# A change to a kernel

A Trainium2 kernel in raw Bass. Each change is traced through the code before it is run; then its result is given, and at the end why.

## The inputs

From the reference program:

~~~python
D_MODEL = 1024
BATCH = 1
SEQ = 512
DEPTH = 2
MIX_WIDTH = D_MODEL
POOL_WIDTH = MIX_WIDTH // 4
POOL_WINDOWS = (2, 4, 8, 16)
POOL_GROUPS = len(POOL_WINDOWS)
POOL_GROUP_DIM = POOL_WIDTH // POOL_GROUPS
HEAD_DIM = 64
ATTN_WIDTH = MIX_WIDTH - POOL_WIDTH
N_HEADS = ATTN_WIDTH // HEAD_DIM
DILATED_PATTERNS = ((128, 1), (512, 4), (2048, 16))
ROPE_THETA = 500000.0
ROPE_DIM = HEAD_DIM // 4
D_FF = 2816
IN_PROJ_WIDTH = POOL_WIDTH + 3 * ATTN_WIDTH
NORM_EPS = 1e-6
MASK_VALUE = -1e30
DEPTH_2 = 1
D_MIX = D_MODEL
D_A = D_MIX // 2
D_B = D_MIX - D_A
H_A = D_A // HEAD_DIM
H_B = D_B // HEAD_DIM
N_KV = 2
GQA = H_B // N_KV
D_KV = N_KV * HEAD_DIM
CHUNK = 128
CMP_BLOCK = 32
CMP_STRIDE = 16
CMP_HIDDEN = 256
SEL_BLOCK = 64
N_SELECT = 16
WINDOW = 512
Q_BLOCK = 128
N_GATES = 3
D_IN = 2 * D_A + D_B + 6 * D_KV + N_GATES * H_B
D_FF_2 = int(math.ceil(8 * D_MODEL / 3 / 256)) * 256
EPS = 1e-6
NEG = -1e30
FORCE = 1e4
_first_inputs = second_inputs
def setup_inputs(seed=0):
    out = dict(first_inputs(seed))
    for name, value in second_inputs(seed + 1).items():
        if name != "x":
            out[name + "_2"] = value
    return out
def setup_inputs(seed=0):
    import zlib
    import numpy as np
    out = dict(_drawn_inputs(seed))
    spreads = {}
    factors = {}
    for name, (base, spread) in spreads.items():
        noise = np.random.default_rng([zlib.crc32(name.encode()), seed]).standard_normal(out[name].shape)
        drawn = base * np.exp(spread * noise) if base else spread * noise
        out[name] = __import__('jax').numpy.asarray(drawn.astype(out[name].dtype))
    for name, factor in factors.items():
        out[name] = (out[name] * factor).astype(out[name].dtype)
    return out
~~~

## The kernel

This version passes the check below. Parts that the changes do not touch are left out, as marked.

~~~python
from contextlib import ExitStack
import numpy as np
import concourse.bass as bass
from concourse import mybir
F32 = mybir.dt.float32
F32R = mybir.dt.float32r
I32 = mybir.dt.int32
ALU = mybir.AluOpType
ACT = mybir.ActivationFunctionType
P = 128
T = 512
D = 1024
KT = D // P
DEPTH = 2
DFF = 2816
FT = DFF // P
NQ = T // P
HD = 64
EPS = 1e-6
SCALE = HD ** -0.5
NEG = -1e30
POOL_W = 256
PAIRS = 6
WINDOWS = (2, 4, 8, 16)
PAD = 8
POOL_OPS = 4 + 10
NKV = 2
NCMP = (T - 32) // 16 + 1
CH = 256
NGATE = 24
SLABS = 16
U_FFN = 3 * FT
U_PROJ = 2 + 3 * PAIRS
U_OUT = KT
U_LAYER = 2 * U_FFN + U_PROJ + U_OUT
U_PROJ2 = 18
U_BLOCK2 = DEPTH * U_LAYER
U_ALL = U_BLOCK2 + U_PROJ2 + U_OUT + U_FFN
ORDER2 = [12, 13, 4, 5, 6, 7, 0, 1, 2, 3, 14, 16, 15, 17, 8, 9, 10, 11]
HEAD_ORDER = np.r_[0:8, 16:40, 8:16, 40:64]
ROPE_READS = 5
LAG2 = 3
TILES2 = (3, 0, 2, 1)
def shape_constants():
    p = np.arange(P)[:, None]
    c = np.arange(T + 384)[None, :]
    d = c - 384 - p
    count = (np.abs(d) <= 64) * 1 + ((d % 4 == 0) & (np.abs(d) <= 256)) + (d % 16 == 0)
    band = np.where(count > 0, np.log(np.maximum(count, 1)) / SCALE, NEG)
    tri = np.where(c[:, :T] - 384 <= p, 0.0, NEG)
    tq = (np.arange(NQ)[None, :, None] * P + np.arange(P)[:, None, None])
    seen = (16 * np.arange(NCMP)[None, None, :] + 31) <= tq
    pos = np.arange(T)
    inv = np.zeros((P, 2, T))
    for g, w in enumerate(WINDOWS):
        lo = np.maximum(pos - w // 2, 0)
        hi = np.minimum(pos + w - 1 - w // 2, T - 1)
        inv[64 * (g % 2):64 * (g % 2) + 64, g // 2, :] = 1.0 / (hi - lo + 1)
    dim = np.tile(HEAD_ORDER, 2)
    freq = np.where(dim < 16, np.float32(500000.0) ** (-(2 * (dim % 8)).astype(np.float32) / np.float32(16)), 0.0)
    cols = np.stack([freq, dim < 16, dim >= 16, (dim < 8) * 1.0 - ((dim >= 8) & (dim < 16))], 1)
    out = {
        "c_band": band, "c_tri": tri, "c_cmpbias": np.where(seen, 0.0, NEG), "c_cmpseen": seen,
        "c_ident": np.eye(P), "c_ones": np.ones((P, P)), "c_invcount": inv,
        "c_causal": p <= np.arange(P)[None, :], "c_rope": cols,
    }
    return {k: np.ascontiguousarray(v.astype(np.float32)) for k, v in out.items()}
def build(nc, d):
    ctx = ExitStack()
    with ctx:
        def sem(name):
            return ctx.enter_context(nc.semaphore(name))
        def sb(name, shape, dt=F32, at=ctx):
            return at.enter_context(nc.sbuf_tensor(name, shape, dt))
        parts = ExitStack()
        xh = sb("xh", [P, KT, T], F32R, at=parts)
        xl = sb("xl", [P, KT, T], F32R, at=parts)
        parts.close()
        sc2 = sb("sc2", [P, 4, 2, T])
        pt2 = sb("pt2", [P, 2, 2, T])
        vst = sb("vst", [P, 2, NQ, HD])
        parts_rest = sb("parts_rest", [P, 3, T])
        x = sb("x", [P, KT, T])
        raw = sb("raw", [P, 2, 2, 8 * P])
        wh = sb("wh", [P, 2, 8, P], F32R)
        wl = sb("wl", [P, 2, 8, P], F32R)
        sq = sb("sq", [P, 4, T])
        rstd = sb("rstd", [P, T])
        ident = sb("ident", [P, P])
        ones = sb("ones", [P, P])
        gains = sb("gains", [P, DEPTH, 3, KT])
        gains2 = sb("gains2", [P, 4, KT])
        gain = sb("gain", [P, 3, KT])
        block1 = ExitStack()
        cos = sb("cos", [P, T], at=block1)
        sin = sb("sin", [P, T], at=block1)
        band = sb("band", [P, T + 384], at=block1)
        invcount = sb("invcount", [P, 2, T], at=block1)
        ropecol = sb("ropecol", [P, 4], at=block1)
        poolw = sb("poolw", [P, DEPTH, 2, HD], at=block1)
        poolscale = sb("poolscale", [P, DEPTH, 2], at=block1)
        poolw_now = sb("poolw_now", [P, 2, HD], at=block1)
        poolscale_now = sb("poolscale_now", [P, 2], at=block1)
        mix1 = ExitStack()
        posi = sb("posi", [P, T], I32, at=mix1)
        cosr = sb("cosr", [P, T], at=mix1)
# ... lines 107 to 136 left out
        bsb = sb("bsb", [P, 4, P], at=mix2)
        causal = sb("causal", [P, P], at=mix2)
        tri = sb("tri", [P, T], at=mix2)
        cmpbias = sb("cmpbias", [P, NQ, NCMP], at=mix2)
        cmpseen = sb("cmpseen", [P, NQ, NCMP], at=mix2)
        wg = sb("wg", [P, KT, NGATE], at=mix2)
        wgh = sb("wgh", [P, KT, NGATE], F32R, at=mix2)
        wgl = sb("wgl", [P, KT, NGATE], F32R, at=mix2)
        gateb = sb("gateb", [NGATE, 1], at=mix2)
        gates = sb("gates", [P, NQ, NGATE], at=mix2)
        vec2 = sb("vec2", [P, 3, 4], at=mix2)
        poscol = sb("poscol", [P, 2, SLABS], at=mix2)
        w2k = sb("w2k", [P, 2, P], at=mix2)
        w2v = sb("w2v", [P, 2, HD], at=mix2)
        kdup = sb("kdup", [P, 2, NKV, T], at=mix2)
        vall = sb("vall", [P, 2, NQ, P], at=mix2)
        qall = sb("qall", [P, 4, T], at=mix2)
        oall = sb("oall", [P, 4, T], at=mix2)
        kcall = sb("kcall", [P, NKV, NCMP + 1], at=mix2)
        vcall = sb("vcall", [P, NKV, HD], at=mix2)
        rstd2 = sb("rstd2", [P, T], at=mix2)
        comp = ExitStack()
        gv = sb("gv", [P, 4, T], at=comp)
        gvtok = sb("gvtok", [P, 4, NQ, P], at=comp)
        wst = sb("wst", [P, 8, P], at=comp)
        vs2 = sb("vs2", [P, 2, T], at=comp)
        def svt(t):
            return shifted[:, t % 2, :].rearrange("p (c n) -> p c n", c=NQ)
        w1 = sb("w1", [P, SLABS, CH], at=comp)
        shifted = sb("shifted", [P, NKV, T], at=comp)
        blk = sb("blk", [P, 2, SLABS, NKV * NCMP], at=comp)
        hidt = sb("hidt", [P, 2, CH], at=comp)
        hid = sb("hid", [P, 2, 2, NKV * NCMP], at=comp)
        comp.close()
        attn2 = ExitStack()
        mh2 = sb("mh2", [P, KT, T], F32R, at=attn2)
        ml2 = sb("ml2", [P, KT, T], F32R, at=attn2)
        qs2 = sb("qs2", [P, 4, T], F32R, at=attn2)
        kh2 = sb("kh2", [P, 2, T], F32R, at=attn2)
        kl2 = sb("kl2", [P, 2, T], F32R, at=attn2)
        kch = sb("kch", [P, NCMP + 1], F32R, at=attn2)
        kcl = sb("kcl", [P, NCMP + 1], F32R, at=attn2)
        vcst = sb("vcst", [P, HD], at=attn2)
        gst = sb("gst", [P, NQ, 3, 4], at=attn2)
        scc = sb("scc", [P, NQ, NCMP], at=attn2)
        ptc = sb("ptc", [P, 2, T], at=attn2)
        smax2 = sb("smax2", [P, 2, 2], at=attn2)
        sneg2 = sb("sneg2", [P, 2, 2], at=attn2)
        sden2 = sb("sden2", [P, 2, 2], at=attn2)
        srec2 = sb("srec2", [P, 2, 2], at=attn2)
        coef2 = sb("coef2", [P, 2, 2], at=attn2)
        cmax = sb("cmax", [P, NQ], at=attn2)
        cden = sb("cden", [P, NQ], at=attn2)
        attn2.close()
        mix2.close()
        B = [ctx.enter_context(nc.psum_tensor(f"bank{i}", [P, T], F32)) for i in range(8)]
        raw_in = [sem("raw_in0"), sem("raw_in1")]
        x_in = [sem("x_in0"), sem("x_in1")]
        gains_in = sem("gains_in")
        const_in = sem("const_in")
        const2_in = sem("const2_in")
        pos_in = sem("pos_in")
        w1k_in = sem("w1k_in")
        w1v_in = sem("w1v_in")
        out_done = sem("out_done")
        split_begun = sem("split_begun")
        hi_split = sem("hi_split")
        split_done = sem("split_done")
        unit_used = sem("unit_used")
        x_done = sem("x_done")
        sq_done = sem("sq_done")
        sq_used = sem("sq_used")
        ss_done = sem("ss_done")
        xh_done = sem("xh_done")
        xl_done = sem("xl_done")
        mean_done = sem("mean_done")
        root_done = sem("root_done")
        rstd_done = sem("rstd_done")
        layer_set = sem("layer_set")
        gu_evac = sem("gu_evac")
        silu_done = sem("silu_done")
        act_part = sem("act_part")
        act_done = sem("act_done")
        acc_done = sem("acc_done")
        trig = sem("trig")
        trig_act = sem("trig_act")
        tables_done = sem("tables_done")
        pool_step = sem("pool_step")
        pool_evac = sem("pool_evac")
        proj_read = sem("proj_read")
        qk_hi = sem("qk_hi")
        qk_lo = sem("qk_lo")
        v_evac = sem("v_evac")
        rope_a = sem("rope_a")
        rope_done = sem("rope_done")
        vt_done = sem("vt_done")
        vtok_done = sem("vtok_done")
        s_done = sem("s_done")
        dve_turn = sem("dve_turn")
        t_done = sem("t_done")
        neg_done = sem("neg_done")
        exp_done = sem("exp_done")
        rec_done = sem("rec_done")
        otok_done = sem("otok_done")
        ot_done = sem("ot_done")
        tr_done = sem("tr_done")
        pte_done = sem("pte_done")
        pv_done = sem("pv_done")
        poolmm_done = sem("poolmm_done")
        out_turn = sem("out_turn")
        pe_turn = sem("pe_turn")
        mh_done = sem("mh_done")
        ml_done = sem("ml_done")
        evac2 = sem("evac2")
        half2 = sem("half2")
        gelu_in = sem("gelu_in")
        gelu_done = sem("gelu_done")
        sq2_done = sem("sq2_done")
        ss2_done = sem("ss2_done")
        mean2 = sem("mean2")
        root2 = sem("root2")
        rstd2_done = sem("rstd2_done")
        wg_part = sem("wg_part")
        wg_done = sem("wg_done")
        gate_mm = sem("gate_mm")
        gate_a = sem("gate_a")
        gate_b = sem("gate_b")
        gate_tr = sem("gate_tr")
        gates_done = sem("gates_done")
# ... lines 266 to 284 left out
        ml2_done = sem("ml2_done")
        stage_open = sem("stage_open")
        staged = sem("staged")
        s2_done = sem("s2_done")
        turn2 = sem("turn2")
        t2_done = sem("t2_done")
        neg2_done = sem("neg2_done")
        exp2_done = sem("exp2_done")
        rec2_done = sem("rec2_done")
        coef2_done = sem("coef2_done")
        p2_done = sem("p2_done")
        cs_done = sem("cs_done")
        ct_step = sem("ct_step")
        ct_done = sem("ct_done")
        ce_done = sem("ce_done")
        cn_step = sem("cn_step")
        cp_done = sem("cp_done")
        ctr_done = sem("ctr_done")
        cpt_done = sem("cpt_done")
        tr2_done = sem("tr2_done")
        pte2_done = sem("pte2_done")
        pv2_done = sem("pv2_done")
        hi2_done = sem("hi2_done")
        lo2_done = sem("lo2_done")
        o2_done = sem("o2_done")
        fin_done = sem("fin_done")
        N_CONST = 5
        N_CONST2 = 14
        STAGED = 4
        LOW_PARTS = 7
        LAYER_COPIES = 3
        block = ctx.enter_context(nc.Block())
        @block.sync
        def _(sp):
            sp.dma_start(posi[:, :], d["positions"].to_broadcast([P, T])).then_inc(pos_in, 16)
            sp.dma_start(ropecol[:, :], d["c_rope"]).then_inc(pos_in, 16)
            sp.dma_start(x[:, 0:4, :], d["x"][:, 0:4, :]).then_inc(x_in[0], 16)
            def load_pair(pair, e, first):
                if not first:
                    sp.wait_ge(split_done, pair * 2 - 2)
                sp.dma_start(raw[:, e, :, :], d["stream"][pair]).then_inc(raw_in[e], 16)
            load_pair(0, 0, True)
            sp.dma_start(x[:, 4:8, :], d["x"][:, 4:8, :]).then_inc(x_in[1], 16)
            load_pair(1, 1, True)
            with sp.Fori(1, U_BLOCK2 // 4 + 1) as i:
                for e in range(2):
                    load_pair(i * 2 + e, e, False)
            sp.wait_ge(x_done, 8 * 8)
            for dst, name in ((wst, "ws_2"), (causal, "c_causal"), (tri, "c_tri"), (cmpbias, "c_cmpbias"),
                              (cmpseen, "c_cmpseen"), (wg, "wg_2"), (gateb, "gate_b_2"), (vec2, "vec_2"),
                              (poscol, "pos_2"), (w2v, "w2v_2")):
                sp.dma_start(dst[tuple([slice(None)] * len(dst.shape))], d[name]).then_inc(const2_in, 16)
            for half in range(2):
                sp.dma_start(w2k[:, :, HD * half:HD * half + HD], d["w2k_2"]).then_inc(const2_in, 16)
                sp.dma_start(bsb[HD * half:HD * half + HD, :, :],
                             d["bs_2"][half:half + 1].to_broadcast([HD, 4, P])).then_inc(const2_in, 16)
            sp.dma_start(w1[:, :, :], d["w1k_2"]).then_inc(w1k_in, 16)
            for e in range(2):
                load_pair((U_BLOCK2 // 4 + 1) * 2 + e, e, False)
            sp.wait_ge(hid_mm, 1)
            sp.dma_start(w1[:, :, :], d["w1v_2"]).then_inc(w1v_in, 16)
            with sp.Fori(U_BLOCK2 // 4 + 2, U_ALL // 4) as i:
                for e in range(2):
                    load_pair(i * 2 + e, e, False)
            sp.wait_ge(fin_done, KT)
            sp.dma_start(d["out"], x[:, :, :]).then_inc(out_done, 16)
            sp.wait_ge(out_done, 16)
        @block.gpsimd
        def _(pool):
            with pool.Fori(0, U_ALL // 4) as i:
                for e in range(2):
                    for h in range(2):
                        u = i * 4 + (2 * e + h)
                        if h == 0:
                            pool.wait_ge(raw_in[e], i * 16 + 16)
                        pool.wait_ge(unit_used, u + 1)
                        nc.gpsimd.nop().then_inc(split_begun, 1)
                        src = raw[:, e, h, :].rearrange("p (k n) -> p k n", k=8)
                        nc.gpsimd.tensor_scalar(wh[:, h, :, :], src, 1.0, 1.0, ALU.mult, ALU.mult)\
                            .then_inc(hi_split, 1)
                        pool.wait_ge(hi_split, u + 1)
                        nc.gpsimd.tensor_tensor(wl[:, h, :, :], src, wh[:, h, :, :].bitcast(F32),
                                                ALU.subtract).then_inc(split_done, 1)
        @block.tensor
        def _(pe):
            pe.nop().then_inc(unit_used, 2)
            pe.nop().then_inc(tr_done, 4)
            pe.nop().then_inc(pv_done, 2)
            pe.nop().then_inc(tr2_done, 4)
            pe.nop().then_inc(pv2_done, 2)
            pe.nop().then_inc(ctr_done, 1)
            def split_product(bank, slot, k, rh, rl, start, stop):
                mm = nc.tensor.matmul(bank, wh[:, slot, k, :], rh, start=start, stop=False)
                mm = nc.tensor.matmul(bank, wh[:, slot, k, :], rl, start=False, stop=False)
                return nc.tensor.matmul(bank, wl[:, slot, k, :], rh, start=False, stop=stop)
            def square_sum(prep, m, bank):
                pe.wait_ge(sq_done, prep * 8 + (m + 1))
                nc.tensor.matmul(bank[:, :], ones[:, :], sq[:, m % 4, :], start=(m == 0), stop=(m == KT - 1))\
                    .then_inc(sq_used, 1)
            def sum_of_sums(prep, bank):
                pe.wait_ge(const_in, 16 * N_CONST)
                pe.wait_ge(sq_used, prep * 8 + 12)
                nc.tensor.matmul(bank[:, :], ones[:, :], rstd[:, :], start=True, stop=True).then_inc(ss_done, 1)
            def first_unit(ready, u, bank):
                pe.wait_ge(split_done, u + 1)
                for k in range(KT):
                    pe.wait_ge(xl_done, ready * 8 + (k + 1))
                    mm = split_product(bank[:, :], 0, k, xh[:, k, :], xl[:, k, :], k == 0, k == KT - 1)
                mm.then_inc(unit_used, 1)
            def unit_blocks(u, slot, bank, ks, hi=xh, lo=xl):
                for k in ks:
                    if k == 0:
                        pe.wait_ge(split_done, u + 1)
                    mm = split_product(bank[:, :], slot, k, hi[:, k, :], lo[:, k, :], k == 0, k == KT - 1)
                if ks[-1] == KT - 1:
                    mm.then_inc(unit_used, 1)
            def feed_forward(n, prep, ready, u0):
                first_unit(ready, u0, B[0])
                for j in range(1, 4):
                    unit_blocks(u0 + j, j % 2, B[j], range(KT))
                    if j == 1:
                        sum_of_sums(prep, B[7])
                with pe.Fori(1, FT // 2) as i:
                    for j in range(4):
                        pe.wait_ge(gu_evac, i * 4 + (n * 2 * FT + (j - 3)))
                        unit_blocks(i * 4 + (u0 + j), j % 2, B[j], range(KT))
                def down(f, f0, at, first, last):
                    h, lo = acth[:, at, :], actl[:, at, :]
                    if not isinstance(at, int):
                        h, lo = h.rearrange("p a t -> p (a t)"), lo.rearrange("p a t -> p (a t)")
                    pe.wait_ge(act_done, f + 1 + n * FT)
# ... lines 416 to 422 left out
                    mm.then_inc(unit_used, 1)
                down(0, 0, 0, True, False)
                down(1, 1, 1, False, False)
                with pe.Fori(1, FT // 2 - 1) as i:
                    for e in range(2):
                        down(i * 2 + e, e, bass.ds(i * 2 + e, 1), False, False)
                down(FT - 2, 0, FT - 2, False, False)
                down(FT - 1, 1, FT - 1, False, True)
            def mixer1(l):
                u0 = l * U_LAYER + U_FFN
# ... lines 433 to 437 left out
                def turn_back(pair):
                    pe.wait_ge(otok_done, pair + 2)
                    for i in range(NQ):
                        tr = nc.tensor.transpose(B[6][:, i * P:(i + 1) * P],
                                                 otok[:, 2 * i:2 * i + 2, :].rearrange("p h d -> p (h d)"), ident[:, :])
                    tr.then_inc(ot_done, 1)
                def pair_steps(j, e, more):
# ... lines 445 to 449 left out
                    def fill(count):
                        for n, k in [work.pop(0) for _ in range(count if more else 0)]:
                            if k == 0:
                                pe.wait_ge(proj_read, l * U_PROJ + j * 3 + (4 + n))
                            unit_blocks(u + n, (slot + n) % 2, B[(slot + n) % 2], [k])
                    def scores(s):
                        a, i = s // 4, P * (s % 4)
                        h = HD * a
                        if s == 0:
                            pe.wait_ge(qk_lo, pair * 4 + 4)
                        pe.wait_ge(t_done, step0 + (s + 1))
                        nc.tensor.matmul(B[(5, 2)[s % 2]][:, :], qs[:, e, a, i:i + P], ks[:, e, a, :],
                                         start=True, stop=False)
                        nc.tensor.matmul(B[(5, 2)[s % 2]][:, :], qs[h:h + HD, e, a, i:i + P], kl[h:h + HD, e, :],
                                         start=False, stop=True).then_inc(s_done, 1)
                    def turn(s):
                        pe.wait_ge(exp_done, step0 + (s + 1))
                        pe.wait_ge(pte_done, step0 + (s + 1))
                        for kt in range(NQ):
                            tr = nc.tensor.transpose(B[(3, 4)[s % 2]][:, kt * P:(kt + 1) * P],
                                                     sc[:, s % 4, kt * P:(kt + 1) * P], ident[:, :])
                        tr.then_inc(tr_done, 1)
                    def values(s):
                        a, i = s // 4, s % 4
                        if s == 0:
                            pe.wait_ge(vtok_done, pair + 1)
                            pe.wait_ge(otok_done, pair + 1)
                        pe.wait_ge(pte_done, step0 + (s + 3))
                        c = HD * (2 * i + a)
                        for kt in range(NQ):
                            mm = nc.tensor.matmul(B[7][:, c:c + HD], pt[:, s % 2, kt * P:(kt + 1) * P],
                                                  vtok[:, e, kt, HD * a:HD * (a + 1)],
                                                  start=(kt == 0), stop=(kt == NQ - 1))
                        mm.then_inc(pv_done, 1)
                    for s in range(8):
                        scores(s)
                        fill((3, 3, 3, 2, 2, 2, 1, 1)[s])
                        if s == 1:
                            pe.wait_ge(v_evac, pair + 1)
                            pe.wait_ge(ml_done, l * 8 + j + 1)
                            for kt in range(NQ):
                                tr = nc.tensor.transpose(B[6][:, kt * P:(kt + 1) * P],
                                                         vraw[:, kt * P:(kt + 1) * P], ident[:, :])
                            tr.then_inc(vt_done, 1)
                        if s in (2, 4) and not more:
                            t = s // 2 - 1
                            pe.wait_ge(pool_step, (l + 1) * POOL_OPS)
                            pe.wait_ge(proj_read, (l + 1) * U_PROJ)
                            pe.nop().then_inc(pe_turn, 1)
                            for h in (0, HD):
                                mm = nc.tensor.matmul(B[t][h:h + HD, :], poolw_now[h:h + HD, t, :],
                                                      padded[h:h + HD, t, PAD:PAD + T], start=True, stop=True)
                            mm.then_inc(poolmm_done, 1)
                        if s >= 2:
                            turn(s - 2)
                        if s >= 3:
                            values(s - 3)
                    fill(2)
                    turn(6)
                    values(5)
                    fill(2)
                    turn(7)
                    values(6)
                    fill(1)
                    values(7)
                    fill(2)
                    if more:
                        turn_back(pair)
                with pe.Fori(0, 2) as it:
                    for e in range(2):
                        pair_steps(it * 2 + e, e, True)
                pair_steps(4, 0, True)
                pair_steps(5, 1, False)
                def out_blocks(m, ks_):
                    unit_blocks(u0 + (U_PROJ + m), m % 2, B[m], ks_, mh1, ml1)
                pe.wait_ge(ml_done, l * 8 + 8)
                out_blocks(0, range(KT - 1))
                turn_back(l * PAIRS + 5)
                out_blocks(1, range(KT - 1))
                pe.wait_ge(ml_done, l * 8 + 9)
                out_blocks(0, [KT - 1])
                out_blocks(1, [KT - 1])
                for m in range(2, KT):
                    out_blocks(m, range(KT))
            with pe.Fori(0, DEPTH) as l:
                feed_forward(l * 2, l * 3, l * 3, l * U_LAYER)
                mixer1(l)
                feed_forward(l * 2 + 1, l * 3 + 2, l * 3 + 2, l * U_LAYER + (U_FFN + U_PROJ + U_OUT))
            for m in range(KT):
                square_sum(6, m, B[0])
            u0 = U_BLOCK2
            first_unit(6, u0, B[4])
            unit_blocks(u0 + 1, 1, B[5], range(KT))
            sum_of_sums(7, B[0])
            def gate_products():
                pe.wait_ge(wg_done, 1)
                for k in range(KT):
                    o = B[0][0:NGATE, :]
                    nc.tensor.matmul(o, wgh[:, k, :], xh[:, k, :], start=(k == 0), stop=False)
                    nc.tensor.matmul(o, wgh[:, k, :], xl[:, k, :], start=False, stop=False)
                    mm = nc.tensor.matmul(o, wgl[:, k, :], xh[:, k, :], start=False, stop=(k == KT - 1))
                mm.then_inc(gate_mm, 1)
            def gate_turn():
                pe.wait_ge(gate_b, 1)
                pe.wait_ge(cmp_done, 3)
                for i in range(NQ):
                    tr = nc.tensor.transpose(B[0][:, NGATE * i:NGATE * (i + 1)], qall[0:NGATE, 0, i * P:(i + 1) * P],
                                             ident[0:NGATE, 0:NGATE])
                tr.then_inc(gate_tr, 1)
            def sum_squares2(n, src, bank):
                for t in range(4):
                    pe.wait_ge(sq2_done, 4 * n + t + 1)
                    mm = nc.tensor.matmul(bank[:, :], ones[:, :], src[:, t, :], start=(t == 0), stop=(t == 3))
                mm.then_inc(ss2_done, 1)
            def hidden(which, bank):
                pe.wait_ge(blk_done, 4 * which + 4)
                pe.wait_ge((w1k_in, w1v_in)[which], 16)
                for s in range(SLABS):
                    mm = nc.tensor.matmul(bank[0:NKV * NCMP, 0:CH], blk[:, which, s, :], w1[:, s, :],
                                          start=(s == 0), stop=(s == SLABS - 1))
                mm.then_inc(hid_mm, 1)
            def hidden_turn(which, bank):
                pe.wait_ge(hid_gelu, which + 1)
                for m in range(2):
                    tr = nc.tensor.transpose(bank[:, CH + HD * m:CH + HD * m + NKV * NCMP],
                                             hidt[0:NKV * NCMP, which, P * m:P * (m + 1)],
                                             ident[0:NKV * NCMP, 0:NKV * NCMP])
                tr.then_inc(hid_tr, 1)
            def compressed_keys():
                pe.wait_ge(hid_done, 1)
                for m in range(2):
                    mm = nc.tensor.matmul(B[2][:, 0:NKV * NCMP], w2k[:, m, :], hid[:, 0, m, :],
                                          start=(m == 0), stop=(m == 1))
                mm.then_inc(cmp_mm, 1)
            def compressed_values():
                pe.wait_ge(hid_done, 2)
                pe.wait_ge(gate_a, 1)
                for kv in range(NKV):
                    for m in range(2):
                        mm = nc.tensor.matmul(B[0][0:NCMP, HD * kv:HD * (kv + 1)],
                                              hid[:, 1, m, NCMP * kv:NCMP * (kv + 1)], w2v[:, m, :],
                                              start=(m == 0), stop=(m == 1))
                mm.then_inc(cmp_mm, 1)
            def gated_turn(t):
                pe.wait_ge(vn_done, t + 1)
                pe.wait_ge(hid_done, 2)
                if t >= 2:
                    pe.wait_ge(gt_done, t - 1)
                for c in range(NQ):
                    tr = nc.tensor.transpose(B[1 + 2 * (t % 2)][:, c * P:(c + 1) * P], gv[:, t, c * P:(c + 1) * P],
                                             ident[:, :])
                tr.then_inc(gt_mm, 1)
            def spatial(t):
# ... lines 603 to 607 left out
                for h in range(2):
                    for c in range(NQ):
                        mm = nc.tensor.matmul(B[2 * (t % 2)][HD * h:HD * (h + 1), c * P:(c + 1) * P],
                                              gvtok[:, t, c, HD * h:HD * (h + 1)], wst[:, 2 * t + h, :],
                                              start=True, stop=True)
                mm.then_inc(sv_mm, 1)
            def token_values(n):
                pe.wait_ge(evac2, 13 + n)
                pe.wait_ge(gt_done, 3 + n)
                for kt in range(NQ):
                    tr = nc.tensor.transpose(B[1 + 2 * n][:, kt * P:(kt + 1) * P], vs2[:, n, kt * P:(kt + 1) * P],
                                             ident[:, :])
                tr.then_inc(v2_mm, 1)
            between = {
                3: [lambda: hidden(0, B[3])],
                5: [gate_products, lambda: hidden_turn(0, B[3])],
                7: [lambda: hidden(1, B[1]), lambda: pe.wait_ge(hid_done, 1), lambda: sum_squares2(0, oall, B[3])],
                8: [compressed_keys, lambda: hidden_turn(1, B[1])],
                9: [compressed_values, lambda: gated_turn(0), lambda: gated_turn(1)],
                10: [lambda: gated_turn(2), lambda: gated_turn(3), gate_turn],
                11: [lambda: spatial(0), lambda: spatial(1)],
                12: [lambda: spatial(2), lambda: spatial(3)],
                14: [lambda: pe.wait_ge(sv_add, 3), lambda: sum_squares2(1, oall, B[0]),
                     lambda: token_values(0), lambda: token_values(1)],
            }
            for n in range(2, U_PROJ2):
                if n >= 4:
                    pe.wait_ge(evac2, n - 3)
                unit_blocks(u0 + n, n % 2, B[4 + n % 4], range(KT))
                for product in between.get(n, ()):
                    product()
            def turn2_(g, s):
                i = TILES2[s % 4]
                G = g * 16 + s
                pe.wait_ge(p2_done, G * 2 + 2)
                pe.wait_ge(pte2_done, G * 2 + 2)
                for c, bank in ((0, B[6]), (1, B[0])):
                    for kt in range(i + 1):
                        tr = nc.tensor.transpose(bank[:, kt * P:(kt + 1) * P], sc2[:, s % 4, c, kt * P:(kt + 1) * P],
                                                 ident[:, :])
                tr.then_inc(tr2_done, 1)
            def compressed_scores(g, hh):
                h = HD * (hh % 2)
                pe.wait_ge(cpt_done, g * 4 + (hh + 1))
                for i in range(NQ):
                    o = B[5][:, (NCMP + 1) * i:(NCMP + 1) * (i + 1)]
                    nc.tensor.matmul(o, qs2[:, hh, i * P:(i + 1) * P], kch[:, :], start=True, stop=False)
                    mm = nc.tensor.matmul(o, qs2[h:h + HD, hh, i * P:(i + 1) * P], kcl[h:h + HD, :],
                                          start=False, stop=True)
                mm.then_inc(cs_done, 1)
            def compressed_turn(g, hh):
                pe.wait_ge(cp_done, g * 4 + (hh + 1))
                for i in range(NQ):
                    tr = nc.tensor.transpose(B[5][0:NCMP, i * P:(i + 1) * P], scc[:, i, :], ident[:, :])
                tr.then_inc(ctr_done, 1)
            def values2(g, s):
                hh, i = s // 4, TILES2[s % 4]
                h = HD * (hh % 2)
                G = g * 16 + s
                if s % 8 == 0:
                    pe.wait_ge(o2_done, g * 2 + (s // 8 + 1))
                if s == 0:
                    pe.wait_ge(staged, (g + 1) * STAGED)
                if s % 4 == 0:
                    pe.wait_ge(cpt_done, g * 4 + (hh + 2))
                pe.wait_ge(pte2_done, G * 2 + 4)
                o = B[7][h:h + HD, i * P:(i + 1) * P]
                for c in range(2):
                    for kt in range(i + 1):
                        nc.tensor.matmul(o, vst[:, c, kt, :], pt2[:, s % 2, c, kt * P:(kt + 1) * P],
                                         start=(c == 0 and kt == 0), stop=False)
                nc.tensor.matmul(o, vcst[0:NCMP, :], ptc[0:NCMP, hh % 2, i * P:(i + 1) * P],
                                 start=False, stop=True).then_inc(pv2_done, 1)
            pe.wait_ge(mean2, 2)
            with pe.Fori(0, NKV) as g:
                pe.wait_ge(lo2_done, g * LOW_PARTS + 4)
                compressed_scores(g, 0)
                for s in range(16):
                    hh, i, par = s // 4, TILES2[s % 4], s % 2
                    h = HD * (hh % 2)
                    n = P * (i + 1)
                    if s % 4 == 0 and s > 0:
                        pe.wait_ge(lo2_done, g * LOW_PARTS + (4 + hh))
                    pe.wait_ge(t2_done, g * 32 + (2 * s + 2))
                    for c in range(2):
                        o = B[1 + 2 * c + par][:, 0:n]
                        nc.tensor.matmul(o, qs2[:, hh, i * P:(i + 1) * P], kh2[:, c, 0:n], start=True, stop=False)
                        mm = nc.tensor.matmul(o, qs2[h:h + HD, hh, i * P:(i + 1) * P], kl2[h:h + HD, c, 0:n],
                                              start=False, stop=True)
                    mm.then_inc(s2_done, 1)
                    if s == 1:
                        compressed_turn(g, 0)
                    if s % 4 == 0 and 0 < s:
                        compressed_scores(g, s // 4)
                    if s >= LAG2:
                        turn2_(g, s - LAG2)
                    if s >= LAG2 + 1:
                        values2(g, s - LAG2 - 1)
                    if s % 4 == 2 and s > 4:
                        compressed_turn(g, s // 4)
                for s in range(16, 17 + LAG2):
                    if s - LAG2 < 16:
                        turn2_(g, s - LAG2)
                    values2(g, s - LAG2 - 1)
            sum_squares2(2, gu, B[5])
            for m in range(2):
                unit_blocks(u0 + (U_PROJ2 + m), m % 2, B[m], range(4), mh2, ml2)
            for k in range(4, KT):
                pe.wait_ge(ml2_done, k + 1)
                unit_blocks(u0 + U_PROJ2, 0, B[0], [k], mh2, ml2)
            unit_blocks(u0 + (U_PROJ2 + 1), 1, B[1], range(4, KT), mh2, ml2)
            for m in range(2, KT):
                unit_blocks(u0 + (U_PROJ2 + m), m % 2, B[m], range(KT), mh2, ml2)
            feed_forward(4, 8, 7, u0 + (U_PROJ2 + U_OUT))
            for m in range(KT):
                square_sum(9, m, B[0])
        @block.scalar
        def _(act):
            for dst, name in ((gains, "gains"), (poolw, "poolw"), (poolscale, "poolscale")):
                act.dma_start(dst[tuple([slice(None)] * len(dst.shape))], d[name]).then_inc(gains_in, 16)
            for dst, name in ((ones, "c_ones"), (ident, "c_ident"), (gains2, "gains2"), (band, "c_band"),
                              (invcount, "c_invcount")):
                act.dma_start(dst[tuple([slice(None)] * len(dst.shape))], d[name]).then_inc(const_in, 16)
            act.nop().then_inc(pte_done, 2)
            act.nop().then_inc(pte2_done, 2)
            act.nop().then_inc(cpt_done, 1)
            def squares(prep, m):
                act.wait_ge(x_done, prep * 8 + (m + 1))
                act.wait_ge(sq_used, prep * 8 + (m + 1))
                nc.scalar.activation(sq[:, m % 4, :], x[:, m, :], ACT.Square).then_inc(sq_done, 1)
            def root(prep):
                act.wait_ge(mean_done, prep + 1)
                nc.scalar.activation(rstd[:, :], rstd[:, :], ACT.Sqrt).then_inc(root_done, 1)
            def prepare(prep, gains_of):
                for m in range(KT):
                    act.wait_ge(x_done, prep * 8 + (m + 1))
                    nc.scalar.activation(xh[:, m, :], x[:, m, :], ACT.Identity, scale=gains_of(m))\
                        .then_inc(xh_done, 1)
                    if m < 4:
                        squares(prep, m)
                for m in range(4, KT):
                    squares(prep, m)
                root(prep)
            def feed_forward(n):
                with act.Fori(0, FT // 2) as i:
                    for e in range(2):
                        act.wait_ge(gu_evac, i * 4 + (n * 2 * FT + (2 * e + 1)))
                        nc.scalar.activation(gn[:, e, :], gn[:, e, :], ACT.Silu).then_inc(silu_done, 1)
            def high_q(pair, e):
                act.wait_ge(rope_done, pair * 2 + 1)
                for a in range(2):
                    r = slice(HD * a, HD * (a + 1))
                    nc.scalar.activation(qs[r, e, a, :], qk[r, 0, :], ACT.Copy).then_inc(qk_hi, 1)
            def high_k(pair, e):
                act.wait_ge(rope_done, pair * 2 + 2)
                for a in range(2):
                    for b in (a, 1 - a):
                        nc.scalar.activation(ks[HD * b:HD * (b + 1), e, a, :], qk[HD * a:HD * (a + 1), 1, :], ACT.Copy)\
                            .then_inc(qk_hi, 1)
            def mixer1(l):
# ... lines 768 to 772 left out
                    def copy_turn(s):
                        act.wait_ge(tr_done, step0 + (s + 5))
                        act.wait_ge(pv_done, step0 + (s + 1))
                        nc.scalar.activation(pt[:, s % 2, :], B[(3, 4)[s % 2]][:, :], ACT.Copy).then_inc(pte_done, 1)
# ... lines 777 to 799 left out
                with act.Fori(0, 2) as it:
                    for e in range(2):
                        pair_steps(it * 2 + e, e, True)
                        act.nop().then_inc(out_turn, 1)
                        nc.scalar.activation(mh1[:, bass.ds(it * 2 + (2 + e), 1), :].rearrange("p a t -> p (a t)"),
# ... lines 805 to 824 left out
            def gelu(n, buf):
                act.wait_ge(gelu_in, n + 1)
                nc.scalar.activation(buf, buf, ACT.Gelu_apprx_tanh).then_inc(gelu_done, 1)
            def root_of(n):
                act.wait_ge(mean2, n + 1)
                nc.scalar.activation(rstd2[:, :], rstd2[:, :], ACT.Sqrt).then_inc(root2, 1)
            def hidden(which, bank):
                act.wait_ge(hid_mm, which + 1)
                nc.scalar.activation(hidt[0:NKV * NCMP, which, :], bank[0:NKV * NCMP, 0:CH], ACT.Gelu_apprx_tanh)\
                    .then_inc(hid_gelu, 1)
            def hidden_copy(which, bank):
                act.wait_ge(hid_tr, which + 1)
                nc.scalar.activation(hid[:, which, :, :],
                                     bank[:, CH:CH + 2 * HD].rearrange("p (m n) -> p m n", m=2)[:, :, 0:NKV * NCMP],
                                     ACT.Copy).then_inc(hid_done, 1)
# ... lines 840 to 876 left out
            def copy_turn2(g, s):
                G = g * 16 + s
                n = P * (TILES2[s % 4] + 1)
                act.wait_ge(tr2_done, G + 5)
                act.wait_ge(pv2_done, G + 1)
                for c, bank in ((0, B[6]), (1, B[0])):
                    nc.scalar.activation(pt2[:, s % 2, c, 0:n], bank[:, 0:n], ACT.Copy).then_inc(pte2_done, 1)
            def compressed_exp(g, hh):
                act.wait_ge(ct_done, g * 4 + (hh + 1))
                nc.scalar.activation(scc[:, :, :], scc[:, :, :], ACT.Exp, scale=SCALE).then_inc(ce_done, 1)
            def compressed_copy(g, hh):
                act.wait_ge(ctr_done, g * 4 + (hh + 2))
                if hh >= 2:
                    act.wait_ge(pv2_done, g * 16 + (4 * (hh - 1) + 2))
                nc.scalar.activation(ptc[0:NCMP, hh % 2, :], B[5][0:NCMP, :], ACT.Copy).then_inc(cpt_done, 1)
            with act.Fori(0, NKV) as g:
                act.wait_ge(evac2, U_PROJ2)
                act.wait_ge(cmp_done, 3)
                act.wait_ge(t2_done, g * 32 + 4)
# ... lines 896 to 931 left out
        def _(dve):
            V = nc.vector
# ... lines 934 to 940 left out
            TURN = 6.283185307179586
# ... lines 942 to 944 left out
            MAGIC = 12582912.0
            PI = 3.1415925
# ... lines 947 to 976 left out
            def inverse_rms(prep, bank):
                V.tensor_scalar(rstd[:, :], bank[:, :], 1.0 / D, EPS, ALU.mult, ALU.add).then_inc(mean_done, 1)
                dve.wait_ge(root_done, prep + 1)
                V.reciprocal(rstd[:, :], rstd[:, :]).then_inc(rstd_done, 1)
                dve.wait_ge(rstd_done, prep + 1)
            def norm(prep, number, bank):
                dve.wait_ge(sq_done, prep * 8 + 2)
                V.tensor_tensor(rstd[:, :], sq[:, 0, :], sq[:, 1, :], ALU.add).then_inc(sq_used, 2)
                for m in range(2, KT):
                    dve.wait_ge(sq_done, prep * 8 + (m + 1))
                    dve.wait_ge(sq_used, prep * 8 + (m + 4))
                    V.tensor_tensor(rstd[:, :], rstd[:, :], sq[:, m % 4, :], ALU.add).then_inc(sq_used, 1)
                dve.wait_ge(ss_done, number + 1)
                inverse_rms(prep, bank)
            def low_part(ready, m, g):
                dve.wait_ge(xh_done, ready * 8 + (m + 1))
                V.scalar_tensor_tensor(xl[:, m, :], x[:, m, :], g, xh[:, m, :].bitcast(F32), ALU.mult, ALU.subtract)\
                    .then_inc(xl_done, 1)
            def update(m, factor, sem_, value):
                dve.wait_ge(sem_, value)
                V.scalar_tensor_tensor(x[:, m, :], B[m][:, :], factor, x[:, m, :], ALU.mult, ALU.add)\
                    .then_inc(x_done, 1)
            def updates(factor, done, ready=None, g=None):
                for m in range(KT):
                    update(m, factor, *done(m))
                    if g is not None and m >= 1:
                        low_part(ready, m - 1, g(m - 1))
                if g is not None:
                    low_part(ready, KT - 1, g(KT - 1))
            def feed_forward(n):
                def evacuate(f, e):
                    if not isinstance(f, int):
                        dve.wait_ge(act_done, f + (n * FT - 1))
                    for j, dst in ((0, gn), (1, un)):
                        dve.wait_ge(unit_used, f * 2 + (ffn_unit[0] + (j + 3)))
                        V.tensor_tensor(dst[:, e, :], B[2 * e + j][:, :], rstd[:, :], ALU.mult)\
                            .then_inc(gu_evac, 1)
# ... lines 1014 to 1033 left out
            def down_done(n, u0):
                return lambda m: (acc_done, n * 7 + (m + 1)) if m < KT - 1 else (unit_used, u0 + (U_FFN + 2))
            def mixer1(l):
# ... lines 1037 to 1041 left out
                dve.wait_ge(pool_step, ps + 2)
                def rope(pair, which, u, bank, part=None):
                    n = pair * 2 + which
                    if part != 1:
                        dve.wait_ge(unit_used, u + 3)
                        V.tensor_tensor(ropet[:, 1, :], bank[:, :], cosr[:, :], ALU.mult).then_inc(rope_a, 1)
                    for a in {None: range(4), 0: (0, 1), 1: (2, 3)}[part]:
                        b = a ^ 1
                        V.tensor_tensor(ropet[32 * b:32 * b + 32, 0, :], bank[32 * a:32 * a + 32, :],
                                        sinr[32 * a:32 * a + 32, :], ALU.mult).then_inc(rope_a, 1)
                    if part != 0:
                        dve.wait_ge(rope_a, n * ROPE_READS + ROPE_READS)
                        dve.nop().then_inc(proj_read, 1)
# ... lines 1055 to 1057 left out
                def low_q(pair, e):
                    dve.wait_ge(qk_hi, pair * 6 + 2)
                    for a in range(2):
                        r, o = slice(HD * a, HD * (a + 1)), slice(HD * (1 - a), HD * (2 - a))
                        V.tensor_tensor(qs[o, e, a, :], qk[r, 0, :], qs[r, e, a, :].bitcast(F32), ALU.subtract)\
                            .then_inc(qk_lo, 1)
                    dve.wait_ge(qk_lo, pair * 4 + 2)
                def low_k(pair, e):
                    dve.wait_ge(qk_hi, pair * 6 + 6)
                    for a in range(2):
                        r = slice(HD * a, HD * (a + 1))
                        V.tensor_tensor(kl[r, e, :], qk[r, 1, :], ks[r, e, a, :].bitcast(F32), ALU.subtract)\
                            .then_inc(qk_lo, 1)
                    dve.wait_ge(qk_lo, pair * 4 + 4)
                def v_out(pair, u, bank):
                    dve.wait_ge(unit_used, u + 3)
                    V.tensor_tensor(vraw[:, :], bank[:, :], rstd[:, :], ALU.mult).then_inc(v_evac, 1)
                    dve.wait_ge(v_evac, pair + 1)
                    dve.nop().then_inc(proj_read, 1)
# ... lines 1077 to 1090 left out
                E = PAD + T + PAD
# ... lines 1092 to 1152 left out
                def output(done, at):
                    h, lo = mh1[:, at, :], ml1[:, at, :]
                    if not isinstance(at, int):
                        h, lo = h.rearrange("p a t -> p (a t)"), lo.rearrange("p a t -> p (a t)")
                    dve.wait_ge(mh_done, done)
                    V.tensor_tensor(lo, B[6][:, :], h.bitcast(F32), ALU.subtract).then_inc(ml_done, 1)
                with dve.Fori(0, 2) as it:
                    for e in range(2):
                        pair_steps(it * 2 + e, e, True)
                        output(l * 8 + it * 2 + (e + 1), bass.ds(it * 2 + (2 + e), 1))
                pair_steps(4, 0, True, True)
                output(l * 8 + 5, 6)
                pair_steps(5, 1, False)
# ... lines 1166 to 1205 left out
            def bank(n):
                dve.wait_ge(unit_used, u0 + n + 3)
                return B[4 + n % 4]
            def scaled(n, dst, last):
                V.tensor_tensor(dst, bank(n)[:, :], rstd[:, :], ALU.mult).then_inc(last, 1)
            def inverse_rms2(n, b, width):
                dve.wait_ge(ss2_done, n + 1)
                V.tensor_scalar(rstd2[:, :], b[:, :], 1.0 / width, EPS, ALU.mult, ALU.add).then_inc(mean2, 1)
                dve.wait_ge(root2, n + 1)
                V.reciprocal(rstd2[:, :], rstd2[:, :]).then_inc(rstd2_done, 1)
                dve.wait_ge(rstd2_done, n + 1)
            def normalised_v():
                inverse_rms2(0, B[3], 512)
                for t in range(4):
                    dve.wait_ge(sq2_done, t + 1)
                    V.scalar_tensor_tensor(gv[:, t, :], gv[:, t, :], vec2[:, 0, t:t + 1], rstd2[:, :],
                                           ALU.mult, ALU.mult).then_inc(vn_done, 1)
            def gate_sums():
                dve.wait_ge(gate_mm, 1)
                V.tensor_tensor(qall[0:NGATE, 0, :], B[0][0:NGATE, :], rstd[0:NGATE, :], ALU.mult).then_inc(gate_a, 1)
            def gate_columns():
                dve.wait_ge(gate_tr, 1)
                V.tensor_copy(gates[:, :, :], B[0][:, 0:NQ * NGATE].rearrange("p (i n) -> p i n", i=NQ))\
                    .then_inc(gates_done, 1)
            def compressed_keys():
                dve.wait_ge(cmp_mm, 1)
                V.memset(kcall[:, :, NCMP:NCMP + 1], 0.0).then_inc(cmp_done, 1)
                V.tensor_copy(kcall[:, :, 0:NCMP], B[2][:, 0:NKV * NCMP].rearrange("p (a n) -> p a n", a=NKV))\
                    .then_inc(cmp_done, 1)
            def compressed_values():
                dve.wait_ge(cmp_mm, 2)
                V.tensor_copy(vcall[0:NCMP, :, :], B[0][0:NCMP, 0:NKV * HD].rearrange("p (a n) -> p a n", a=NKV))\
                    .then_inc(cmp_done, 1)
            def gated(t):
                dve.wait_ge(gelu_done, 8)
                dve.wait_ge(sv_mm, t + 1)
                if t >= 2:
                    dve.wait_ge(a_done, t - 1)
                V.tensor_tensor(svt(t), B[2 * (t % 2)][:, :].rearrange("p (c n) -> p c n", c=NQ),
                                bsb[:, t:t + 1, :].to_broadcast([P, NQ, P]), ALU.add).then_inc(sv_add, 1)
                dve.wait_ge(sv_add, t + 1)
                V.tensor_tensor(gu[:, t, :], gu[:, t, :], shifted[:, t % 2, :], ALU.mult).then_inc(a_done, 1)
# ... lines 1248 to 1262 left out
            for n in range(U_PROJ2):
# ... lines 1264 to 1302 left out
                else:
                    scaled(n, gu[:, n - 6, :], gelu_in)
                    dve.wait_ge(gelu_in, n - 1)
                dve.nop().then_inc(evac2, 1)
                for work in beside.get(n, ()):
                    work()
# ... lines 1309 to 1311 left out
            def wide(v):
                return v.rearrange("p (i a) -> p i a", a=1).to_broadcast([P, NQ, NCMP])
            def compressed_max(g, hh):
                H = g * 4 + hh
# ... lines 1316 to 1323 left out
            def compressed_normalise(g, hh):
                H = g * 4 + hh
# ... lines 1326 to 1335 left out
            with dve.Fori(0, NKV) as g:
# ... lines 1337 to 1343 left out
                def low_queries(hd):
                    a = hd % 2
                    r, o = slice(HD * a, HD * (a + 1)), slice(HD * (1 - a), HD * (2 - a))
                    dve.wait_ge(hi2_done, g * LOW_PARTS + (hd + 4))
                    V.tensor_tensor(qs2[o, hd, :], qall[r, bass.ds(g * 2 + hd // 2, 1), :].rearrange("p a t -> p (a t)"),
                                    qs2[r, hd, :].bitcast(F32), ALU.subtract).then_inc(lo2_done, 1)
# ... lines 1350 to 1359 left out
                def normalise2(s):
                    i, par, hh = TILES2[s % 4], s % 2, s // 4
                    n = P * (i + 1)
                    G = g * 16 + s
# ... lines 1364 to 1372 left out
                def output2(t2, done):
                    dve.wait_ge(pv2_done, done)
                    V.tensor_scalar(oall[:, bass.ds(g * 2 + t2, 1), :].rearrange("p a t -> p (a t)"), B[7][:, :],
                                    1.0, None, ALU.mult).then_inc(o2_done, 1)
                for s in range(16):
# ... lines 1378 to 1380 left out
                    G = g * 16 + s
# ... lines 1382 to 1414 left out
            for m in range(KT):
                V.scalar_tensor_tensor(x[:, m, :], x[:, m, :], gains2[:, 3, m:m + 1], rstd[:, :], ALU.mult, ALU.mult)\
                    .then_inc(fin_done, 1)
def lay_out(inputs):
    a = {k: np.asarray(v) for k, v in inputs.items()}
    def cols(w, c):
        return w[:, c:c + P].reshape(8, P, P).transpose(1, 0, 2)
    units = []
    def ffn(g, u, dn):
        for f in range(FT):
            units.append(cols(g, f * P))
            units.append(cols(u, f * P))
        for f in range(FT):
            units.append(dn[f * P:(f + 1) * P].reshape(P, 8, P))
# ... lines 1429 to 1446 left out
    def tiles(v):
        v = v.reshape(*v.shape[:-1], -1, P)
        return np.moveaxis(v, -1, 0)
# ... lines 1450 to 1470 left out
def kernel(**inputs):
# ... lines 1472 to 1475 left out
    d = {k[3:]: nc.dram_tensor(k, v.shape, mybir.dt.from_np(v.dtype), kind="ExternalInput").ap()
         for k, v in arrays.items()}
    d["out"] = nc.dram_tensor("out_dram", (P, KT, T), F32, kind="ExternalOutput").ap()
# ... lines 1479 to 1483 left out
~~~

## The check

Each version is built for the chip and then run in the instruction-level simulator with its race detector on. The run must end, and the outputs must be finite and agree with the reference within bounds. A version can fail by a data race, a semaphore race, a deadlock, NaN or inf, wrong values, a read of memory that it has not written, or a refusal by the build. The simulator fills memory that was never written with NaN and refuses most reads of bytes that still belong to an earlier tile. The race detector takes semaphore waits and drains, with what follows from them, as order. Queue order serves between TensorE's matmuls and transposes, except in the row-tile case below; on another engine it does not order a compute instruction's write after an earlier compute instruction's read, whatever the distance. It also counts as data races, when nothing orders them, two engines on one PSUM bank and 32-partition quadrant, reads included; two matmuls from different row tiles of one tiling mode into one bank and quadrant; and two Pool instructions in which different Q7 cores both read or both write the same 16 partitions, the cores being counted from each operand's start partition. A wait on an engine's compute instruction covers its earlier compute instructions. Most reads of SBUF or PSUM bytes last written under another tensor's name are refused, padding included.

## Change 1, to the kernel above

~~~diff
--- before.py
+++ after.py
@@ -39,6 +39,7 @@
 ORDER2 = [12, 13, 4, 5, 6, 7, 0, 1, 2, 3, 14, 16, 15, 17, 8, 9, 10, 11]
 HEAD_ORDER = np.r_[0:8, 16:40, 8:16, 40:64]
 ROPE_READS = 5
+WARM_PRODUCTS = 8
 LAG2 = 3
 TILES2 = (3, 0, 2, 1)
 def shape_constants():
@@ -198,7 +199,7 @@
         pos_in = sem("pos_in")
         w1k_in = sem("w1k_in")
         w1v_in = sem("w1v_in")
-        out_done = sem("out_done")
+        out_done = [sem(f"out_done{part}") for part in range(4)]
         split_begun = sem("split_begun")
         hi_split = sem("hi_split")
         split_done = sem("split_done")
@@ -346,9 +347,12 @@
             with sp.Fori(U_BLOCK2 // 4 + 2, U_ALL // 4) as i:
                 for e in range(2):
                     load_pair(i * 2 + e, e, False)
-            sp.wait_ge(fin_done, KT)
-            sp.dma_start(d["out"], x[:, :, :]).then_inc(out_done, 16)
-            sp.wait_ge(out_done, 16)
+            for part in range(4):
+                sp.wait_ge(fin_done, 2 * part + 2)
+                sp.dma_start(d["out"][:, 2 * part:2 * part + 2, :], x[:, 2 * part:2 * part + 2, :])\
+                    .then_inc(out_done[part], 16)
+            for part in range(4):
+                sp.wait_ge(out_done[part], 16)
         @block.gpsimd
         def _(pool):
             with pool.Fori(0, U_ALL // 4) as i:
@@ -525,10 +529,10 @@
                 pe.wait_ge(ml_done, l * 8 + 8)
                 out_blocks(0, range(KT - 1))
                 turn_back(l * PAIRS + 5)
-                out_blocks(1, range(KT - 1))
+                out_blocks(1, range(4))
                 pe.wait_ge(ml_done, l * 8 + 9)
                 out_blocks(0, [KT - 1])
-                out_blocks(1, [KT - 1])
+                out_blocks(1, range(4, KT))
                 for m in range(2, KT):
                     out_blocks(m, range(KT))
             with pe.Fori(0, DEPTH) as l:
@@ -680,6 +684,9 @@
                                  start=False, stop=True).then_inc(pv2_done, 1)
             pe.wait_ge(mean2, 2)
             with pe.Fori(0, NKV) as g:
+                pe.wait_ge(evac2, 15)
+                for _ in range(WARM_PRODUCTS):
+                    nc.tensor.matmul(B[6][:, :], ones[:, :], x[:, 0, :], start=True, stop=True)
                 pe.wait_ge(lo2_done, g * LOW_PARTS + 4)
                 compressed_scores(g, 0)
                 for s in range(16):
~~~

### Trace

1. The diff, hunk by hunk.
- `WARM_PRODUCTS = 8`: a Python constant.
- `out_done` becomes a list of four semaphores.
- sync block: one store of `x` to `d["out"]` becomes four stores of two k-slices each. Each waits on `fin_done` 2, 4, 6, 8; four final waits follow.
- `mixer1` on TensorE: `out_blocks(1, range(KT - 1))` and `out_blocks(1, [KT - 1])` become `range(4)` and `range(4, KT)`. This touches B[1], weight slot 1, `mh1`/`ml1` and `unit_used`.
- block 2 attention loop on TensorE: at the head of each `g`, `pe.wait_ge(evac2, 15)` and eight matmuls `ones` x `x[:, 0, :]` into B[6].

2. Output semaphores. The only printed uses of `out_done` are in the sync block, and all are indexed now. Each gets one DMA with +16 and one wait for 16. No two transfers in flight share a count, so the hazard the Trainium skill's DMA page describes for a shared semaphore does not arise. The total rises by three. The printed declarations come to roughly 120 names and about 20 lines are left out, under the 256 on the core, of which some are reserved.

3. Output order. DVE runs `for m in range(KT)` with `fin_done` +1 per slice. Part 0 waits for 2: slices m=0,1 written, and x[:, 0:2] is read. Part 1 waits for 4 and reads 2:4. Part 3 waits for 8 and reads 6:8. Could a later DVE write touch a slice already being sent? While part 0 is in flight DVE writes x[:, 2..7], disjoint bytes in each partition. DRAM slices are disjoint too: `[:, 2*part:2*part+2, :]` covers 0..7 exactly once. Source and destination are both [128, 2, 512] F32. The order between fin writes and the transfer rests on the wait on the writing instructions themselves.

4. `out_blocks` split. `unit_blocks` uses `start` at k == 0 and `stop` at k == 7, and increments when `ks[-1] == KT - 1`. New sequence: unit 0 k=0..6 in B[0]; `turn_back`; unit 1 k=0..3 in B[1]; wait `ml_done` l*8+9; unit 0 k=7 with increment; unit 1 k=4..7 with increment at k=7. All k of unit 1 appear once. The increments come in the old order, slot 0 first and then slot 1, so Pool's `unit_used >= u + 1` frees the same slots as before. The wait on `split_done` sits at k == 0 in the first part, before every later read of slot 1.

5. Can that split deadlock? The wait for l*8+9 needs DVE's last low part, which needs `turn_back`'s transposes in B[6]; those are issued earlier on TensorE. The products moved behind the wait (unit 1, k=4..6) feed only B[1], whose finishing increment was already behind that wait in the old order. Nothing between can be waiting for them. The operands `mh1`, `ml1` for k=4..6 are covered by l*8+8, and the moved reads stand behind l*8+9, a later point. Accumulation of B[1] is interrupted only by a matmul in B[0], another bank, so its written bits stay.

6. Warm products, operand legality. `ones` is [128,128] F32 and `x[:, 0, :]` is [128,512] F32, giving [128,512] fp32, one whole bank. `square_sum` pairs `ones` with an F32 [128,512] operand in the same form. Both start at partition 0 with full rows.

7. Who wrote `ones` and `x[:, 0, :]`, and is TensorE ordered after it? `ones` arrives under `const_in`, and `sum_of_sums` waits for `16 * N_CONST`. For `x`, the last write is DVE's final-norm scaling at the end of block 1. `first_unit(6, ...)` waits `xl_done >= 6*8 + 1` for k = 0, an increment by a DVE instruction that itself reads x[:, 0, :] and follows that scaling. That covers the write. `x` is allocated from `ctx` itself; the `parts` region reused by `sc2`, `pt2`, `vst` is `xh`/`xl`, so no other tensor's name covers these bytes.

8. Who next writes `x[:, 0, :]`? By its printed form `update` reads B[m], and in block 2 that is the result of the output projection. TensorE issues those units after the whole `g` loop, and the Trainium skill's TensorE page says matmuls complete in program order. The increment DVE must see, from a block 2 output unit, therefore comes after the last warm read. The DVE call site is in left-out lines, but a correct update must wait for that product.

9. B[6] at g = 0: which access is the latest before the warm writes? Units go to `B[4 + n % 4]`, so n = 2, 6, 10, 14 land in B[6]. Units 15, 16, 17 use B[7], B[4], B[5]. `between` products use B[0] to B[3]. The reader of unit 14 is DVE, and the `dve.nop().then_inc(evac2, 1)` after n = 14 makes the count 15. The added wait asks for exactly 15. With 14 it would have covered only n = 13.

10. Does that nop mean the read has completed? In the printed `else` branch DVE waits on `gelu_in` before the nop, so the read is finished. Unit 14's own branch lies in left-out lines. Printed evidence: ACT waits `evac2 >= U_PROJ2` before the attention work on `qall`, so these increments must stand for completed evacuations at least for the last unit. Whether each query unit has its own wait is not visible; the common nop used per unit points that way.

11. B[6] at g = 1: last reader is ACT's `copy_turn2(0, 15)`. `pte2_done` starts at 2 and gains 2 per step, so after G = 15 it is 2 + 32 = 34. TensorE's last `values2(0, 15)` waits `G*2 + 4 = 34`. That stands in the program before the g = 1 warm products, so ACT's reads of B[6] are over. No transpose is outstanding either: s = 18 runs only `values2(0, 15)`.

12. Reads of B[6] after the warm products. `copy_turn2(1, 0)` waits `tr2_done >= 21`; 4 initial plus 16 from g = 0 is 20, so 21 needs `turn2_(1, 0)`, issued after the warm matmuls. For g = 0 it waits 5, likewise. The copy reads columns 0:n and the transposes fill kt = 0..i, the same columns, so no warm value reaches `pt2`. The bits in B[6] were set by unit 14 before and are set by `start=True` products now, the same state for the transposes.

13. Deadlock through the new wait? `evac2` 15 needs only DVE work up to n = 14, fed by units and `between` products all issued earlier on TensorE. At g = 1 the count is already 18. Only DVE increments `evac2`, in order, so no semaphore race. Every B[6] matmul or transpose uses full 128-row operands, so no two row tiles meet there.

14. Weighing. The output split, the reordering and the g = 1 entry close on printed numbers. The riskiest new access is the g = 0 warm write of B[6] against DVE's read of unit 14, closed by `pe.wait_ge(evac2, 15)` to the extent that the unseen branch waits before its nop. Should it not, that wait would not order the read before the warm write. The forecast is a pass.

Verdict before the run: it passes the check (chance of passing: 88 in 100).

### Result

The version passed the check.

## Why change 1 passed

A near version failed with a data race:

~~~text
PsumBankConflict: PSUM bank conflict (core 0): DVE READ(bank5) and the earlier PE WRITE(bank5) both use PSUM bank 5, partitions 0-31, and nothing orders them: the earlier instruction is PE instruction #9333 and engine DVE is only synchronized with PE instructions through #9325.
Prior Instruction I-3276 :  PE Matmult out=[dt.float32@bank5_set:[[512, 128], [1, 512]]] in=[dt.float32@x_set:[[4096, 128], [1, 512]], dt.float32@ones_set:[[128, 128], [1, 128]]] start_tensor_calc=True stop_tensor_calc=True tile_size=(128, 128) tile_position=(0, 0) 
[cut]
~~~

From that version to this one:

~~~diff
--- before.py
+++ after.py
@@ -685,7 +685,7 @@
             pe.wait_ge(mean2, 2)
             with pe.Fori(0, NKV) as g:
-                pe.wait_ge(cpt_done, g * 4 + 1)
+                pe.wait_ge(evac2, 15)
                 for _ in range(WARM_PRODUCTS):
-                    nc.tensor.matmul(B[5][:, :], ones[:, :], x[:, 0, :], start=True, stop=True)
+                    nc.tensor.matmul(B[6][:, :], ones[:, :], x[:, 0, :], start=True, stop=True)
                 pe.wait_ge(lo2_done, g * LOW_PARTS + 4)
                 compressed_scores(g, 0)
~~~

The place most likely to break is the eight warm products. They write a PSUM bank right after the projection units, whose results DVE may still be reading. Units go to `B[4 + n % 4]`, so B[6] last held unit 14, and units 15, 16 and 17 use B[7], B[4] and B[5]. DVE raises `evac2` once per unit, so `pe.wait_ge(evac2, 15)` puts unit 14's evacuation before the first warm write. The unit loop uses the same convention: `pe.wait_ge(evac2, n - 3)`. At g = 1, `values2(0, 15)` has already waited for `pte2_done` 34, so ACT's copies out of B[6] are over.

The near version wrote B[5], the bank of unit 17. Its wait `cpt_done, g * 4 + 1` is met at g = 0 by `act.nop().then_inc(cpt_done, 1)` and says nothing about DVE. The message shows a DVE read of bank5 unordered with PE #9333, DVE being synchronized only through #9325. The gap of eight equals `WARM_PRODUCTS`, so the pair is likely unit 17's evacuation against the last warm product. The message does not print the read instruction.

The deciding rule is stated by the check and by the Trainium skill's PSUM page: two engines may not be on one bank and quadrant without order.

On a chip. No chip run of this version is shown, and a pass in the simulator leaves that open.

The trace in hindsight. The forecast was right. Step 9 decided it: B[6] last holds unit 14 and `evac2` 15 is exactly its evacuation. Step 11 closed g = 1, with one false detail: "s = 18 runs only `values2(0, 15)`". The range ends at 19; s = 18 runs `turn2_(0, 15)` and `values2(0, 14)`, and s = 19 runs only `values2(0, 15)`. The count 34 stands. Step 2 is false in "roughly 120 names": the printed declarations make 101 semaphores before the change and 104 after, with 19 lines unseen. Step 10 rested on unit 14's left-out branch, and step 8 on a left-out DVE call site. The pass reports no race at either.

To carry over. When filler matmuls are added after a rotating set of PSUM banks, find which unit last used the target bank and wait for the count that its reader raises. A wait that a nop's preset at the start already meets orders nothing on the first trip.
